# A change to a kernel

A Trainium2 kernel in raw Bass for eight cores. Each change is traced through the code before it is run; then its result is given, and at the end why.

## The inputs

From the reference program:

~~~python
D_MODEL = 1024
BATCH = 16
SEQ = 4096
DEPTH = 2
ATTN_WIDTH = D_MODEL // 2
ATTN_HEAD_DIM = 64
N_ATTN_HEADS = ATTN_WIDTH // ATTN_HEAD_DIM
Q_BLOCK = 128
SSM_WIDTH = D_MODEL // 4
SSM_GROUP_CH = 16
SSM_GROUPS = SSM_WIDTH // SSM_GROUP_CH
SSM_STATE = 64
POOL_WIDTH = D_MODEL // 4
POOL_WINDOWS = (2, 4, 8, 16)
POOL_GROUPS = len(POOL_WINDOWS)
POOL_CH = POOL_WIDTH // POOL_GROUPS
N_BRANCHES = 3
D_FF = 4 * D_MODEL
NORM_EPS = 1e-6
IN_SPLITS = (ATTN_WIDTH, ATTN_WIDTH, ATTN_WIDTH, N_ATTN_HEADS, SSM_WIDTH, POOL_WIDTH, N_BRANCHES * D_MODEL)
IN_COLS = sum(IN_SPLITS)
IN_OFFSETS = tuple(int(o) for o in np.cumsum(IN_SPLITS)[:-1])
def setup_inputs(seed: int = 0) -> dict:
    key = jax.random.key(seed)
    ks = jax.random.split(key, 32)
    f32 = jnp.float32
    L = DEPTH
    nrm = lambda k, shape, scale: jax.random.normal(k, shape, f32) * scale
    a_im_base = math.pi * jnp.arange(SSM_STATE, dtype=f32)
    return {
        'x': nrm(ks[0], (BATCH, SEQ, D_MODEL), 1.0),
        'mix_norm': 1.0 + nrm(ks[1], (L, D_MODEL), 0.02),
        'w_in': nrm(ks[2], (L, D_MODEL, IN_COLS), D_MODEL ** -0.5),
        'b_forget': jax.random.uniform(ks[3], (L, N_ATTN_HEADS), f32, 1.0, 5.0),
        'q_norm': 1.0 + nrm(ks[4], (L, ATTN_HEAD_DIM), 0.02),
        'k_norm': 1.0 + nrm(ks[5], (L, ATTN_HEAD_DIM), 0.02),
        'ssm_a_re': -0.5 + nrm(ks[6], (L, SSM_GROUPS, SSM_STATE), 0.01),
        'ssm_a_im': a_im_base + nrm(ks[7], (L, SSM_GROUPS, SSM_STATE), 0.01),
        'ssm_log_dt': jax.random.uniform(ks[8], (L, SSM_GROUPS), f32, math.log(1e-3), math.log(1e-1)),
        'ssm_b_re': nrm(ks[9], (L, SSM_GROUPS, SSM_STATE, SSM_GROUP_CH), (2 * SSM_GROUP_CH) ** -0.5),
        'ssm_b_im': nrm(ks[10], (L, SSM_GROUPS, SSM_STATE, SSM_GROUP_CH), (2 * SSM_GROUP_CH) ** -0.5),
        'ssm_c_re': nrm(ks[11], (L, SSM_GROUPS, SSM_GROUP_CH, SSM_STATE), SSM_STATE ** -0.5),
        'ssm_c_im': nrm(ks[12], (L, SSM_GROUPS, SSM_GROUP_CH, SSM_STATE), SSM_STATE ** -0.5),
        'ssm_d': nrm(ks[13], (L, SSM_WIDTH), 1.0),
        'w_glu': nrm(ks[14], (L, SSM_WIDTH, 2 * SSM_WIDTH), SSM_WIDTH ** -0.5),
        'pool_w': nrm(ks[15], (L, POOL_GROUPS, POOL_CH, POOL_CH), POOL_CH ** -0.5),
        'pool_scale': 1.0 + nrm(ks[16], (L, POOL_WIDTH), 0.02),
        'w_br_attn': nrm(ks[17], (L, ATTN_WIDTH, D_MODEL), ATTN_WIDTH ** -0.5),
        'w_br_ssm': nrm(ks[18], (L, SSM_WIDTH, D_MODEL), SSM_WIDTH ** -0.5),
        'w_br_pool': nrm(ks[19], (L, POOL_WIDTH, D_MODEL), POOL_WIDTH ** -0.5),
        'b_gate': nrm(ks[20], (L, N_BRANCHES * D_MODEL), 0.01),
        'w_out': nrm(ks[21], (L, D_MODEL, D_MODEL), D_MODEL ** -0.5),
        'mlp_norm': 1.0 + nrm(ks[22], (L, D_MODEL), 0.02),
        'w_up': nrm(ks[23], (L, D_MODEL, D_FF), D_MODEL ** -0.5),
        'w_down': nrm(ks[24], (L, D_FF, D_MODEL), D_FF ** -0.5),
    }
~~~

## The kernel

This version passes the check below. Parts that the changes do not touch are left out, as marked.

~~~python
import contextlib
import math
import numpy as np
import concourse.bass as bass
import concourse.mybir as mybir
from concourse.bass_utils import run_bass_kernel_spmd
F32 = mybir.dt.float32
BF16 = mybir.dt.bfloat16
ALU = mybir.AluOpType
AF = mybir.ActivationFunctionType
AX = mybir.AxisListType
D = 1024
DEPTH = 2
DFF = 4096
# ... lines 15 to 31 left out
        self.eng, self.idx, self.fn, self.deps, self.dma = eng, idx, fn, deps, dma
# ... lines 33 to 57 left out
    def op(self, eng, fn, reads=(), writes=(), dma=False):
        reads = [self._b(x) for x in reads]
        writes = [self._b(x) for x in writes]
        deps = {}
        for b in reads:
            if b.w is not None:
                deps[id(b.w)] = b.w
        for b in writes:
            if b.w is not None:
                deps[id(b.w)] = b.w
            for o in b.r.values():
                deps[id(o)] = o
        o = Op(eng, len(self.q[eng]), fn, list(deps.values()), dma)
        if dma:
            i = self.ndma[eng]
            self.ndma[eng] += 1
            o.sem = (eng, i % N_DMA_SEMS)
            o.semval = 16 * (i // N_DMA_SEMS + 1)
        self.q[eng].append(o)
        for b in reads:
            key = ("dma", eng, o.idx) if dma else eng
            b.r[key] = o
        for b in writes:
            b.w = o
            b.r = {}
        for d in o.deps:
            if not d.dma:
                d.needs_inc = True
        return o
    def dma(self, eng, out, in_, reads=(), writes=(), **kw):
        return self.op(eng, lambda e: e.dma_start(out=out, in_=in_, **kw), reads, writes, dma=True)
# ... lines 89 to 152 left out
class View:
# ... lines 154 to 159 left out
        self.seen = set()
# ... lines 161 to 163 left out
    def zone(self, off, end):
        pos = [int(off * 1024)]
        lim = int(end * 1024)
        def sb(name, shape, dtype, names=None):
            n = 1
            for d in shape[1:]:
                n *= d
            nb = n * (2 if dtype == BF16 else 4)
            nb = (nb + 31) // 32 * 32
            a = pos[0]
            pos[0] = a + nb
            assert pos[0] <= lim, (self.pfx, name, pos[0], lim)
            iv = (a, a + nb)
            self.ivs.append(iv)
            if names is None:
                self.gen.append(iv)
            else:
                for x in names:
                    self.special[x] = iv
            ap = self.c.arena[0:shape[0], a // 4:(a + nb) // 4]
            if dtype != F32:
                ap = ap.bitcast(dtype)
            ap = ap[:, 0:n]
            if len(shape) > 2:
                ks = ["a%d" % i for i in range(len(shape) - 1)]
                ap = ap.rearrange("p (" + " ".join(ks) + ") -> p " + " ".join(ks),
                                  **{k: d for k, d in zip(ks, shape[1:])})
            return ap
        return sb
    def resolve(self, names):
        out = []
        for n in names:
# ... lines 196 to 199 left out
            else:
                if n not in self.seen:
                    self.seen.add(n)
                    if n in self.special:
                        sn = self.c.snapshot([self.special[n]], self)
                    else:
                        if self.snap is None:
                            self.snap = self.c.snapshot(self.gen, self)
                        sn = self.snap
# ... lines 209 to 213 left out
    def op(self, eng, fn, reads=(), writes=(), dma=False):
        o = self.base.op(eng, fn, self.resolve(reads), self.resolve(writes), dma)
        self.last[("d",) + o.sem if dma else eng] = o
        return o
    def dma(self, eng, out, in_, reads=(), writes=(), **kw):
        return self.op(eng, lambda e: e.dma_start(out=out, in_=in_, **kw), reads, writes, dma=True)
# ... lines 220 to 226 left out
    def ps(self, bank, nb=1):
# ... lines 228 to 237 left out
def make_identity(s, ident, name="ident"):
    s.op("pool", lambda e: e.memset(ident[:], 1.0), writes=[name])
    s.op("pool", lambda e: e.affine_select(out=ident[:], in_=ident[:], pattern=[[-1, 128]],
                                           compare_op=ALU.is_equal, fill=0.0, base=0, channel_multiplier=1),
         reads=[name], writes=[name])
# ... lines 243 to 247 left out
def phase_a(c, l, NSEQ, S, x_d, P, scr, xname):
    s = View(c, f"a{l}.", {"pA0": [0], "pA1": [1], "pA2": [2], "pA3": [3], "pN0": [4], "pN1": [5], "pP": [6],
                           "pC": [7]})
    TT = 512
    NTS = S // TT
    NT = NSEQ * NTS
# ... lines 254 to 262 left out
    gcol = z("gcol", [128, 8], F32, ["gcol"])
# ... lines 264 to 266 left out
    ident = z("ident", [128, 128], BF16, ["ident"])
    identf = z("identf", [128, 128], F32, ["identf"])
# ... lines 269 to 279 left out
    hT = [h0, z("hT1", [128, 8, TT], BF16)]
# ... lines 281 to 296 left out
    mul, add, sub = ALU.mult, ALU.add, ALU.subtract
    def load(i):
        if i < NT:
            s.dma("sp", X[i % 2][:], x_d[:, i * TT:(i + 1) * TT].rearrange("(k p) t -> p k t", p=128),
                  reads=xname(i), writes=[f"X{i % 2}"])
    load(0)
    s.dma("act", gcol[:], P["mix_norm"][l].rearrange("(kc p) -> p kc", p=128), writes=["gcol"],
          allow_slow_non_contiguous=True)
# ... lines 305 to 317 left out
    for i, nm in ((0, "q_norm"), (1, "k_norm")):
# ... lines 319 to 328 left out
    def consts():
# ... lines 330 to 337 left out
    def make_mt():
        for g, w in enumerate(POOL_WINDOWS):
# ... lines 340 to 347 left out
            TT_(s, "pool", MT[:, g * 3 + 0, :], mtmp[:], identf[:], sub, ["mtmp", "identf"], ["MT"])
            TS(s, "dve", mrat[:], iot[:], 1.0, add, ["iot"], ["mrat"])
            s.op("dve", lambda e: e.reciprocal(out=mrat[:], in_=mrat[:]), reads=["mrat"], writes=["mrat"])
            TS(s, "dve", mrat[:], mrat[:], float(w), mul, ["mrat"], ["mrat"], scalar2=1.0, op1=ALU.max)
            TT_(s, "dve", mrat[:], mrat[:], mtmp[:], mul, ["mrat", "mtmp"], ["mrat"])
            TT_(s, "dve", MT[:, g * 3 + 2, :], mrat[:], identf[:], sub, ["mrat", "identf"], ["MT"])
# ... lines 354 to 357 left out
                 reads=["mtmp"], writes=["mtmp"])
            CP(s, "pool", MT[:, g * 3 + 1, :], mtmp[:], ["mtmp"], ["MT"])
    ctr = {"a": 0, "n": 0, "v": 0, "q": 0}
    def front(i):
        if i >= NT:
# ... lines 363 to 376 stand in the diff
        if i == 0:
            PN, pn = pA[0], "pA0"
        else:
            PN, pn = pN[ctr["n"] % 2], f"pN{ctr['n'] % 2}"
            ctr["n"] += 1
        MM(s, PN[:], onesf[:], A0[:], ["onesf", "acc0"], [pn])
        ACTF(s, lnx[:], PN[:], AF.Ln, [pn], ["lnx"], scale=1.0 / D, bias=EPS)
        ACTF(s, R[:], lnx[:], AF.Exp, ["lnx"], ["R"], scale=-0.5)
        yield
        H, hn = hT[i % 2], f"hT{i % 2}"
        for kc in range(8):
            s.op("dve", lambda e, kc=kc: e.scalar_tensor_tensor(
                out=H[:, kc, :], in0=Xt[:, kc, :], scalar=gcol[:, kc:kc + 1], in1=R[:], op0=mul, op1=mul),
                reads=[xn, "gcol", "R"], writes=[hn])
            yield
        s.dma("sp", scr["hT"][:, i * TT:(i + 1) * TT].rearrange("(k p) t -> p k t", p=128), H[:], reads=[hn],
              writes=[f"@hT{i}"])
        load(i + 2)
        yield
    def back(i):
        if i < 0 or i >= NT:
            return
        q_, tq = divmod(i, NTS)
# ... lines 400 to 420 left out
        for kc in range(2):
            for g in (2 * kc, 2 * kc + 1):
                po = 64 * (g % 2)
# ... lines 424 to 454 left out
        (i, isk, n, PA, pan, SQ, sn) = item
# ... lines 456 to 470 left out
    def do_slot(i, kind, n):
# ... lines 472 to 487 left out
        elif kind == "u":
# ... lines 489 to 492 left out
            CP(s, "act" if n == 0 else "dve", U[:, n],
# ... lines 494 to 498 left out
        elif kind == "f":
            for kc in range(8):
                MM(s, PA[:, 0:264], H[:, kc, 128 * n:128 * n + 128], win[:, kc, 1536:1800], ["winv", "winp", hn], [pan],
                   start=(kc == 0), stop=(kc == 7))
            TT_(s, "dve", fl[b][:, n, :], PA[:, 0:8], bfg[:], add, [pan, "bfg"], [f"fl{b}"])
            CP(s, "dve", ub[b][:, n, :], PA[:, 8:264], [pan], [f"ub{b}"])
        else:
            for kc in range(8):
                MM(s, PA[:], H[:, kc, 128 * n:128 * n + 128], win[:, kc, 1024:1536], ["winv", hn], [pan],
                   start=(kc == 0), stop=(kc == 7))
            CP(s, "act", vst[0][:, :, n, :], PA[:].rearrange("p (h c) -> p h c", h=8), [pan], ["vst"])
            if n == 3:
                s.dma("sp", scr["v"][q_, :, :, tq * 4:tq * 4 + 4, :].rearrange("h p j c -> p h (j c)"),
                      vst[0][:].rearrange("p h j c -> p h (j c)"), reads=["vst"], writes=[f"@v{q_}_{tq}"])
    def step(gens):
        for g in list(gens):
            try:
# ... lines 516 to 524 stand in the diff
        gens = [back(i - 1), front(i + 1)]
        if i < NT:
            for sl in slots(i):
                do_slot(*sl)
                if len(pend) > 1 or (pend and sl[1] == "u"):
                    norm(pend.pop(0))
# ... lines 531 to 533 left out
def make_scratch(nc, NSEQ, S):
    T = NSEQ * S
    QT = SSM_QT
    shapes = {
        "qT": ([NSEQ, 8, 64, S], BF16), "kT": ([NSEQ, 8, 64, S], BF16), "c3": ([NSEQ, 8, 3, S], BF16),
        "v": ([NSEQ, 8, 128, S // 128, 64], BF16), "hT": ([D, T], BF16), "h2T": ([D, T], BF16),
        "su": ([NSEQ, 16, 8, 16, S // QT, QT // 8], F32), "gy": ([NSEQ, 16, 8, 16, S // 8], BF16),
# ... lines 541 to 547 stand in the diff
PARAM_SHAPES = {
    "mix_norm": [DEPTH, D], "w_in": [DEPTH, D, INC], "b_forget": [DEPTH, NH], "q_norm": [DEPTH, DH],
    "k_norm": [DEPTH, DH], "ssm_a_re": [DEPTH, 16, 64], "ssm_a_im": [DEPTH, 16, 64], "ssm_log_dt": [DEPTH, 16],
    "ssm_b_re": [DEPTH, 16, 64, 16], "ssm_b_im": [DEPTH, 16, 64, 16], "ssm_c_re": [DEPTH, 16, 16, 64],
    "ssm_c_im": [DEPTH, 16, 16, 64], "ssm_d": [DEPTH, 256], "w_glu": [DEPTH, 256, 512],
    "pool_w": [DEPTH, 4, 64, 64], "pool_scale": [DEPTH, 256], "w_br_attn": [DEPTH, 512, D],
    "w_br_ssm": [DEPTH, 256, D], "w_br_pool": [DEPTH, 256, D], "b_gate": [DEPTH, 3 * D],
    "w_out": [DEPTH, D, D], "mlp_norm": [DEPTH, D], "w_up": [DEPTH, D, DFF], "w_down": [DEPTH, DFF, D],
# ... lines 556 to 558 left out
def TT_(s, eng, out, in0, in1, op, reads, writes):
    return s.op(eng, lambda e: e.tensor_tensor(out=out, in0=in0, in1=in1, op=op), reads, writes)
def TS(s, eng, out, in0, scalar1, op0, reads, writes, scalar2=None, op1=None):
    if op1 is None:
        return s.op(eng, lambda e: e.tensor_scalar(out=out, in0=in0, scalar1=scalar1, scalar2=None, op0=op0),
                    reads, writes)
    return s.op(eng, lambda e: e.tensor_scalar(out=out, in0=in0, scalar1=scalar1, scalar2=scalar2, op0=op0, op1=op1),
                reads, writes)
def ACTF(s, out, in_, func, reads, writes, scale=1.0, bias=None):
    if bias is None:
        return s.op("act", lambda e: e.activation(out=out, in_=in_, func=func, scale=scale), reads, writes)
    return s.op("act", lambda e: e.activation(out=out, in_=in_, func=func, scale=scale, bias=bias), reads, writes)
def CP(s, eng, out, in_, reads, writes):
    if eng == "act":
        return s.op("act", lambda e: e.copy(out=out, in_=in_), reads, writes)
    return s.op(eng, lambda e: e.tensor_copy(out=out, in_=in_), reads, writes)
def MM(s, out, lhsT, rhs, reads, writes, start=True, stop=True):
    return s.op("pe", lambda e: e.matmul(out, lhsT=lhsT, rhs=rhs, start=start, stop=stop), reads, writes)
def TR(s, out, in_, ident, reads, writes):
    return s.op("pe", lambda e: e.transpose(out=out, in_=in_, identity=ident), reads, writes)
# ... lines 579 to 592 left out
def run_gens(gens):
    gens = list(gens)
    while gens:
        for g in list(gens):
            try:
                next(g)
            except StopIteration:
                gens.remove(g)
def ssm_background(c, l, NSEQ, S, P, scr):
    s = View(c, f"g{l}.", {"bg0": [6], "bg1": [7]})
    bgp = [c.ps(6), c.ps(7)]
    sb = s.zone(66, 194)
    NTS = S // SSM_QT
    QT = SSM_QT
    JQ = QT // 64
    NQ = S // QT
    NS = S // 64
    NC8 = S // 8
    mul, add, sub = ALU.mult, ALU.add, ALU.subtract
    identf = sb("identf", [128, 128], F32)
    ident = sb("identb", [128, 128], BF16)
    acol = sb("acol", [128, 3, 8], F32)
# ... lines 615 to 620 stand in the diff
    RWr = sb("RWr", [128, 8, 65], F32)
    RWi = sb("RWi", [128, 8, 65], F32)
    tA = [[sb(f"tA{i}{j}", [128, 512], F32) for j in range(2)] for i in range(2)]
    bst = sb("bst", [128, 2, 8, 16], F32)
    bb = sb("bb", [128, 2, 8, 16], F32)
# ... lines 626 to 629 left out
    C0 = [sb(f"C0{i}", [128, 2, 128], BF16) for i in range(2)]
# ... lines 631 to 647 left out
    YS = [sb(f"YS{i}", [128, 2, QT], BF16) for i in range(2)]
    bk = [0]
    def bank():
        i = bk[0] % 2
        bk[0] += 1
# ... lines 653 to 659 stand in the diff
              P["ssm_log_dt"][l:l + 1, :].rearrange("o (k gl) -> o k gl", gl=2)[:, :, gl].partition_broadcast(64),
              writes=[f"acol2{gl}"], allow_slow_non_contiguous=True)
    for i in range(2):
# ... lines 663 to 679 stand in the diff
        TS(s, "dve", wglu[:, kc, 256:512], tA[0][kc][:, 256:512], 0.5, mul, [f"tA0{kc}"], ["wglu"])
    def setup():
        are, aim, dt = acol[:, 0, :], acol[:, 1, :], acol[:, 2, :]
        ardt, w, sn, cs, mag, t1, t2, den, cfr, cfi, nr = (sm[:, i, :] for i in range(11))
        ACTF(s, dt, dt, AF.Exp, ["acol20", "acol21"], ["acol"])
        TT_(s, "dve", ardt, are, dt, mul, ["acol", "acol0"], ["ardt"])
        TT_(s, "dve", w, aim, dt, mul, ["acol", "acol1"], ["w"])
        yield
        ACTF(s, mag, ardt, AF.Exp, ["ardt"], ["mag"])
        sincos(s, "dve", w, sn, cs, t1, t2, ["w"], "0")
# ... lines 690 to 692 left out
        TT_(s, "dve", abi, sn, mag, mul, ["sin0", "mag"], ["PW"])
        TS(s, "dve", nr, abr, -1.0, add, ["PW"], ["nr"])
        TT_(s, "dve", t1, are, are, mul, ["acol0", "sc10", "cos0"], ["ta"])
        TT_(s, "dve", t2, aim, aim, mul, ["acol1", "sc20", "cos0"], ["tb"])
        TT_(s, "dve", den, t1, t2, add, ["ta", "tb"], ["den"])
        s.op("dve", lambda e: e.reciprocal(out=den, in_=den), reads=["den"], writes=["den"])
        yield
        TT_(s, "dve", cfr, nr, are, mul, ["nr", "acol0", "acol1"], ["cfr"])
        TT_(s, "dve", t1, abi, aim, mul, ["PW", "acol0", "acol1"], ["ta"])
# ... lines 702 to 717 left out
        PB, pbn = bank()
        for part in range(2):
# ... lines 720 to 725 left out
        for part in range(2):
# ... lines 727 to 795 left out
        def mats(k):
            z = k % 2
            for part in range(2):
                PB, pbn = bank()
# ... lines 800 to 809 left out
            for gl in range(2):
                rr = slice(64 * gl, 64 * gl + 64)
                for half in range(2):
                    PB, pbn = bank()
                    if half == 0:
# ... lines 815 to 819 left out
                        for part in range(2):
                            MM(s, PB[:, 128:512], BP[z][rr, part, 56:64, :].rearrange("p e c -> p (e c)"),
                               wCA[z][rr, part, 0:24, :].rearrange("p e c -> p (e c)"), [f"BP{z}", f"wCA{z}"], [pbn],
                               start=False, stop=(part == 1))
                    else:
                        for part in range(2):
                            MM(s, PB[:], BP[z][rr, part, 56:64, :].rearrange("p e c -> p (e c)"),
                               wCA[z][rr, part, 24:56, :].rearrange("p e c -> p (e c)"), [f"BP{z}", f"wCA{z}"], [pbn],
                               start=(part == 0), stop=(part == 1))
                    yield
                    CP(s, "dve", wM[z][:, gl, 4 * half:4 * half + 4, :], PB[:].rearrange("p (d m) -> p d m", d=4),
                       [pbn], [f"wM{z}"])
# ... lines 832 to 834 left out
        yield from products(0)
        for k in range(8):
            gens = [mats(k)]
            if k + 1 < 8:
                gens.append(products(k + 1))
            while gens:
                for g in list(gens):
                    try:
                        next(g)
# ... lines 844 to 849 stand in the diff
                  scr["su"][q, 2 * gp:2 * gp + 2].rearrange("g t c Q x -> (t c) g (Q x)"),
                  reads=[f"@su{q}_{tq}_{2 * gp + g}" for tq in range(NTS) for g in range(2)], writes=[f"U_{gp}"])
        uv = U[:].rearrange("p g (Q m j) -> p g Q m j", Q=NQ, m=8)
        def loadbt(gp):
            s.dma("sp", wBT[gp % 2][:].rearrange("p a m n -> p (a m n)"), scr["wbt"][gp], reads=[f"@dbt{gp}"],
# ... lines 855 to 857 left out
        for _ in range(10):
            yield
        for gp in range(8):
            BTk, btn = wBT[gp % 2], f"wBT{gp % 2}"
            for gl in range(2):
                g = 2 * gp + gl
                for part in range(2):
                    for m in range(8):
                        MM(s, bgp[part][64 * gl:64 * gl + 64, gp * NS:(gp + 1) * NS],
                           BTk[:, part, m, 64 * gl:64 * gl + 64], uv[:, g, :, m, :], [f"U_{gp}", btn],
                           [f"bg{part}"], start=(m == 0), stop=(m == 7))
# ... lines 869 to 898 left out
    def outputs(q):
# ... lines 900 to 914 left out
        for _ in range(3):
# ... lines 916 to 934 left out
        def mms(g):
            z = (g // 2) % 2
            k, gl = divmod(g, 2)
# ... lines 938 to 968 left out
    def glu(q):
        T = U[:].rearrange("p (kc t) x -> p kc t x", kc=2)
# ... lines 971 to 973 left out
        for kc in range(2):
# ... lines 975 to 980 left out
        for _ in range(8):
            yield
        for Q in range(NQ):
            O, on = YS[Q % 2], f"YS{Q % 2}"
            for kc2 in range(2):
                B, bn = bank()
                A, an = bank()
                for (dstp, dn, off) in ((B, bn, 256), (A, an, 0)):
                    for kc in range(2):
                        MM(s, dstp[:, 0:QT], wglu[:, kc, off + 128 * kc2:off + 128 * kc2 + 128],
                           T[:, kc, :, Q * 64:(Q + 1) * 64], ["wglu"] + tn, [dn], start=(kc == 0), stop=(kc == 1))
                ACTF(s, sg[kc2][:], B[:, 0:QT], AF.Tanh, [bn], [f"sg{kc2}"], scale=0.5)
                yield
                s.op("dve", lambda e, kc2=kc2, A=A: e.scalar_tensor_tensor(
                    out=W_[kc2][:], in0=sg[kc2][:], scalar=1.0, in1=A[:, 0:QT], op0=add, op1=mul),
                    reads=[f"sg{kc2}", an], writes=[f"W_{kc2}"])
                CP(s, "pool", O[:, kc2, :].rearrange("p (j m t) -> p t m j", m=8, t=8),
                   W_[kc2][:].rearrange("p (t m j) -> p t m j", t=8, m=8), [f"W_{kc2}"], [on])
                yield
            s.dma("sp", scr["yssmT"][q, :, Q * QT:(Q + 1) * QT].rearrange("(kc p) t -> p kc t", p=128), O[:],
                  reads=[on], writes=[f"@ys{q}_{Q}"])
            yield
# ... lines 1003 to 1008 stand in the diff
        yield from glu(q)
SSM_QT = 512
def phase_b(c, l, NSEQ, S, P, scr, precast):
    s = View(c, f"b{l}.", {"pS0": [0, 1], "pS1": [2, 3], "pO0": [4], "pO1": [5]})
    NJ = S // 128
    NI = NJ // 4
    NTS = S // 512
    sb = s.zone(0, 66)
    ident = sb("ident", [128, 128], BF16)
    msk = sb("msk", [128, 256], BF16)
    vh = [sb(f"vh{i}", [128, NJ, 128], BF16) for i in range(2)]
    qT = [sb(f"qT{i}", [128, S], BF16) for i in range(2)]
    kT = [sb(f"kT{i}", [128, S], BF16) for i in range(2)]
# ... lines 1022 to 1024 left out
    oc_ = [sb(f"oc{i}", [128, 512], F32) for i in range(2)]
# ... lines 1026 to 1030 left out
    def load(g):
        if g >= len(heads):
            return
        q_, h = heads[g]
        b = g % 2
        s.dma("sp", kT[b][0:64, :], scr["kT"][q_, h], reads=[f"@k{q_}_{t}_{h // 2}" for t in range(NTS)],
              writes=[f"kT{b}"])
        s.dma("sp", qT[b][0:64, :], scr["qT"][q_, h], reads=[f"@q{q_}_{t}_{h // 2}" for t in range(NTS)],
              writes=[f"qT{b}"])
        s.dma("sp", qT[b][96:99, :], scr["c3"][q_, h], reads=[f"@c{q_}_{t}" for t in range(NTS)], writes=[f"qc{b}"])
# ... lines 1041 to 1051 stand in the diff
                                           fill=0.0, base=-128, channel_multiplier=-1), reads=["msk"], writes=["msk"])
    TS(s, "dve", msk[:], msk[:], -1.0, ALU.add, ["msk"], ["msk"], scalar2=1.0e30, op1=ALU.mult)
    LOOK = 2
    pairs = []
    for g, (q_, h) in enumerate(heads):
        for i4 in range(NI):
            for jp in range(2 * i4 + 2):
                pairs.append((g, q_, h, i4, jp))
    def stage1(t):
# ... lines 1061 to 1065 left out
        for u in range(2):
            j = 2 * jp + u
            jj = j - 4 * i4
            MM(s, PS[:, u * 512 + c0:u * 512 + 512], kT[b][:, j * 128:(j + 1) * 128],
               qT[b][:, i4 * 512 + c0:(i4 + 1) * 512], [f"qT{b}", f"kT{b}", f"qc{b}", f"kc{b}"], [psn], start=True,
               stop=(jj < 0))
            if jj >= 0:
                MM(s, PS[:, u * 512 + c0:u * 512 + jj * 128 + 128], ident[:], msk[:, 128 - 128 * u:256],
                   ["ident", "msk"], [psn], start=False, stop=True)
        ACTF(s, PT[:, :, c0:512], PS[:].rearrange("p (u x) -> p u x", u=2)[:, :, c0:512], AF.Exp, [psn], [ptn])
    def stage2(t):
# ... lines 1077 to 1081 left out
        for u in range(2):
            j = 2 * jp + u
            cb = 128 * max(0, j - 4 * i4)
            MM(s, PO[:, cb:512], vh[b][:, j, :], PT[:, u, cb:512], [ptn, f"vh{b}"], [pon],
               start=(j == 0), stop=(j == 4 * i4 + 3))
        if jp == 2 * i4 + 1:
            Y, yn = yb[gi % 2], f"yb{gi % 2}"
            OC, ocn = oc_[gi % 2], f"oc{gi % 2}"
            CP(s, "dve", OC[:], PO[:], [pon], [ocn])
            s.op("dve", lambda e: e.reciprocal(out=rc[:], in_=OC[64:128, :]), reads=[ocn], writes=["rc"])
            TT_(s, "dve", Y[:], OC[0:64, :], rc[:], ALU.mult, [ocn, "rc"], [yn])
            s.dma("pool", scr["yattnT"][q_, h * 64:(h + 1) * 64, i4 * 512:(i4 + 1) * 512], Y[:], reads=[yn],
# ... lines 1094 to 1102 stand in the diff
    done = 0
    alive = True
    pre = list(precast)
# ... lines 1106 to 1159 stand in the diff
    pbr = [c.ps(2), c.ps(3), c.ps(4)]
    po = [c.ps(5), c.ps(6)]
    pss = c.ps(7)
    mul, add, sub = ALU.mult, ALU.add, ALU.subtract
    def load(i):
        if i >= NT:
            return
        q_, tq = divmod(i, NTS)
        b = i % 2
        ts = slice(tq * TT, (tq + 1) * TT)
        s.dma("sp", hT[b][:], scr["hT"][:, i * TT:(i + 1) * TT].rearrange("(k p) t -> p k t", p=128),
              reads=[f"@hT{i}"], writes=[f"hT{b}"])
        s.dma("sp", yT[b][:, 0:4, :], scr["yattnT"][q_, :, ts].rearrange("(k p) t -> p k t", p=128),
              reads=[f"@ya{q_}_{h}_{tq}" for h in range(8)], writes=[f"ya{b}"])
        s.dma("sp", yT[b][:, 4:6, :], scr["yssmT"][q_, :, ts].rearrange("(k p) t -> p k t", p=128),
              reads=[f"@ys{q_}_{tq}"], writes=[f"ys{b}"])
        s.dma("sp", yT[b][:, 6:8, :], scr["ypoolT"][q_, :, ts].rearrange("(k p) t -> p k t", p=128),
              reads=[f"@yp{q_}_{tq}"], writes=[f"yp{b}"])
    def loadx(i):
        if i < NT:
            s.dma("sp", X[i % 2][:], x_d[:, i * TT:(i + 1) * TT].rearrange("(k p) t -> p k t", p=128),
                  reads=xname(i), writes=[f"X{i % 2}_{oc}" for oc in range(8)])
    wsrc = scr["wg"].rearrange("(k p) n -> p k n", p=128)
    wgd = [f"@wg{k}" for k in range(8)]
    def loadwg(m2):
        for b in range(3):
            o = b * D + 256 * m2
            s.dma("sp", wgs[m2][:, :, b, :], wsrc[:, :, o:o + 256], reads=wgd, writes=[f"wg{b}_{m2}"])
# ... lines 1188 to 1206 stand in the diff
    for hf in range(2):
        s.dma("sp", wout[:, :, 512 * hf:512 * hf + 512],
# ... lines 1209 to 1226 stand in the diff
        H, hn = hT[b2], f"hT{b2}"
        cs = slice(mc * 128, mc * 128 + 128)
        z = (i * 8 + mc) % 2
        Y = yT[b2]
        for b in range(3):
            PG, pgn = pg[ng[0] % 2], f"pg{ng[0] % 2}"
            ng[0] += 1
            for kc in range(8):
                MM(s, PG[:], wgs[mc // 2][:, kc, b, 128 * (mc % 2):128 * (mc % 2) + 128], H[:, kc, :], [f"wg{b}_{mc // 2}", hn], [pgn], start=(kc == 0),
                   stop=(kc == 7))
            G, gn = gt[b][z], f"gt{b}{z}"
            s.op("act", lambda e, G=G, PG=PG, b=b: e.activation(out=G[:], in_=PG[:], func=AF.Sigmoid, scale=1.0,
                                                                bias=bgc[:, b * 8 + mc:b * 8 + mc + 1]),
                 reads=[pgn, "bgc"], writes=[gn])
            wt, wn, k0, nk, yn = ((wba, "wba", 0, 4, f"ya{b2}"), (wbs, "wbs", 4, 2, f"ys{b2}"),
                                  (wbp, "wbp", 6, 2, f"yp{b2}"))[b]
            for kc in range(nk):
                MM(s, pbr[b][:], wt[:, kc, cs], Y[:, k0 + kc, :], [wn, yn], [f"pbr{b}"], start=(kc == 0),
# ... lines 1245 to 1247 left out
        TT_(s, "pool", g0[:], g0[:], g1[:], add, [f"gt0{z}", f"gt1{z}"], [f"gt0{z}"])
        TT_(s, "pool", mrg[b2][:, mc, :], g0[:], g2[:], add, [f"gt0{z}", f"gt2{z}"], [f"mrg{b2}"])
    def outp(i, oc):
# ... lines 1251 to 1253 left out
        for kc in range(8):
# ... lines 1255 to 1257 left out
        SQ, sn = sqx[oc % 2], f"sqx{oc % 2}"
# ... lines 1259 to 1275 left out
        for kc in kcs:
# ... lines 1277 to 1298 left out
def phase_mlp(c, l, T, x_d, scr, xout_d, hook):
    s = View(c, f"m{l}.", {"pu0": [0], "pu1": [1], "pu2": [2], "pu3": [3], "pd0": [4], "pd1": [5], "pd2": [6],
                           "pd3": [7]})
    TT = 512
    NT = T // TT
    z = s.zone(0, 66)
    hT = [z("hT0", [128, 8, TT], BF16, ["hT0"]), z("hT1", [128, 8, TT], BF16)]
    actT = z("actT", [128, 32, TT], BF16)
# ... lines 1307 to 1309 left out
    z = s.zone(70, 134)
    wup = [z(f"wup{g}", [128, 8, 512], BF16, [f"wup{g}"]) for g in range(8)]
    z = s.zone(134, 198)
    wdn = z("wdn", [128, 32, D], BF16)
    pu = [c.ps(i) for i in range(4)]
    pd = [c.ps(4 + i) for i in range(4)]
    def load(i):
        if i < NT:
            s.dma("sp", hT[i % 2][:], scr["h2T"][:, i * TT:(i + 1) * TT].rearrange("(k p) t -> p k t", p=128),
                  reads=[f"@h2_{i}"], writes=[f"hT{i % 2}"])
    def loadup(g):
        s.dma("sp", wup[g][:], scr["wup"].rearrange("(k p) n -> p k n", p=128)[:, :, 512 * g:512 * g + 512],
              reads=[f"@wup{k}" for k in range(8)], writes=[f"wup{g}"])
    load(0)
    for g in range(4):
        loadup(g)
    yield "pre"
# ... lines 1327 to 1336 stand in the diff
        for fc in range(32):
            Pb, pb = pu[fc % 4], f"pu{fc % 4}"
            for kc in range(8):
                MM(s, Pb[:], wup[fc // 4][:, kc, 128 * (fc % 4):128 * (fc % 4) + 128], H[:, kc, :],
                   [f"wup{fc // 4}", hn], [pb], start=(kc == 0), stop=(kc == 7))
            A, an = actT[:, fc, :], f"actT{fc}"
            R, rn = rl[fc % 3], f"rl{fc % 3}"
            ACTF(s, R[:], Pb[:], AF.Relu, [pb], [rn])
            TT_(s, "dve", A, R[:], Pb[:], ALU.mult, [pb, rn], [an])
    def down(i, post):
        ring = []
        def loadr(oc):
            z = nr[0] % NX
            nr[0] += 1
            s.dma("sp", xr[z][:], x_d[oc * 128:(oc + 1) * 128, i * TT:(i + 1) * TT], reads=[f"@xc{l}_{i}"],
                  writes=[f"xr{z}"])
            ring.append(z)
        for oc in range(4):
            loadr(oc)
        for oc in range(8):
# ... lines 1357 to 1363 stand in the diff
                  writes=[f"@x{l + 1}_{i}_{oc}"])
            if oc + 4 < 8:
                loadr(oc + 4)
            if post is not None:
                for _ in range(2):
                    if post is not None and next(post) == "main":
                        post = None
        if post is not None:
            upto(post, "main")
    for i in range(NT):
        up(i)
        load(i + 2)
        down(i, hook() if hook is not None and i == NT - 1 else None)
        yield i
def upto(gen, mark):
    for v in gen:
        if v == mark:
            return True
    return False
def precasts(l, P, scr):
    out = []
    for k in range(8):
        rr = slice(128 * k, 128 * k + 128)
# ... lines 1387 to 1393 stand in the diff
    for k in range(8):
        rr = slice(128 * k, 128 * k + 128)
        out.append((scr["wup"][rr, :], P["w_up"][l, rr, :], f"@wup{k}"))
    for k in range(8):
        rr = slice(512 * k, 512 * k + 512)
        out.append((scr["wdn"][rr, :], P["w_down"][l, rr, :], f"@wdn{k}"))
    if l + 1 < DEPTH:
        for k in range(8):
            rr = slice(128 * k, 128 * k + 128)
            out.append((scr["win"][rr, :], P["w_in"][l + 1, rr, 0:2056], f"@win{k}"))
    return out
def build_full(NSEQ, S, depth=DEPTH):
    T = NSEQ * S
    NT = T // 512
    nc = bass.Bass("TRN2", target_bir_lowering=False)
    x = nc.dram_tensor("x", [D, T], F32, kind="ExternalInput").ap()
    y = nc.dram_tensor("y", [D, T], F32, kind="ExternalOutput").ap()
    P = declare_params(nc)
    scr = make_scratch(nc, NSEQ, S)
    xa = scr["xa"]
    with contextlib.ExitStack() as es:
        c = Ctx(nc, es)
        nxt = [None]
        for l in range(depth):
            xin = x if l == 0 else xa
            def xname(i, l=l):
                return [f"@x{l}_{i}_{oc}" for oc in range(8)] if l else []
            a = nxt[0] if l else phase_a(c, l, NSEQ, S, xin, P, scr, xname)
# ... lines 1422 to 1433 stand in the diff
            upto(cgen, NT - 1)
            upto(m, "pre")
            upto(cgen, None)
            upto(m, None)
# ... lines 1438 to 1440 left out
def make_in_map(inputs, cid, NSEQ):
    x = np.asarray(inputs["x"], dtype=np.float32)
    S = x.shape[1]
    m = {"x": np.ascontiguousarray(x[cid * NSEQ:(cid + 1) * NSEQ].reshape(NSEQ * S, D).T)}
# ... lines 1445 to 1447 left out
def read_out(y, NSEQ, S):
    return np.asarray(y).T.reshape(NSEQ, S, D)
def kernel(**inputs):
    B, S, _ = np.asarray(inputs["x"]).shape
    NSEQ = B // NCORES
    key = (NSEQ, S)
    if key not in _NC_CACHE:
        _NC_CACHE[key] = build_full(NSEQ, S)
# ... lines 1456 to 1462 left out
~~~

## The check

Each version is built for the chip and then run in the instruction-level simulator with its race detector on. The run must end, and the outputs must be finite and agree with the reference within bounds. A version can fail by a data race, a semaphore race, a deadlock, NaN or inf, wrong values, a read of memory that it has not written, or a refusal by the build. The simulator fills memory that was never written with NaN and refuses most reads of bytes that still belong to an earlier tile.

## Change 1, to the kernel above

~~~diff
--- before.py
+++ after.py
@@ -363,14 +363,15 @@
             return
         Xt, xn = X[i % 2], f"X{i % 2}"
         A0, A1 = acc
+        ae = "dve" if l == 0 and i == 0 else "pool"
         for j in range(4):
             SQ, sn = sqx[0], "sqx"
             ACTF(s, SQ[:], Xt[:, 2 * j:2 * j + 2, :], AF.Square, [xn], [sn])
             if j == 0:
-                TT_(s, "pool", A0[:], SQ[:, 0, :], SQ[:, 1, :], add, [sn], ["acc0"])
+                TT_(s, ae, A0[:], SQ[:, 0, :], SQ[:, 1, :], add, [sn], ["acc0"])
             else:
-                TT_(s, "pool", A1[:], SQ[:, 0, :], SQ[:, 1, :], add, [sn], ["acc1"])
-                TT_(s, "pool", A0[:], A0[:], A1[:], add, ["acc0", "acc1"], ["acc0"])
+                TT_(s, ae, A1[:], SQ[:, 0, :], SQ[:, 1, :], add, [sn], ["acc1"])
+                TT_(s, ae, A0[:], A0[:], A1[:], add, ["acc0", "acc1"], ["acc0"])
             yield
         for _ in range(3):
             yield
@@ -516,9 +517,12 @@
                 next(g)
             except StopIteration:
                 gens.remove(g)
+    if l == 0:
+        load(1)
     yield from front(0)
     yield "main"
-    load(1)
+    if l:
+        load(1)
     consts()
     make_mt()
     for i in range(NT + 1):
@@ -541,7 +545,7 @@
         "yattnT": ([NSEQ, 512, S], BF16), "yssmT": ([NSEQ, 256, S], BF16), "ypoolT": ([NSEQ, 256, S], BF16),
         "xa": ([D, T], F32), "wm": ([8, 128, 2048], BF16), "wca": ([8, 128, 2048], BF16),
         "wbt": ([8, 128, 2048], BF16), "win": ([D, 2056], BF16), "wg": ([D, 3 * D], BF16), "wba": ([512, D], BF16),
-        "wbs": ([256, D], BF16), "wbr": ([256, D], BF16), "wout": ([D, D], BF16), "wup": ([D, DFF], BF16),
+        "wbs": ([256, D], BF16), "wbp": ([256, D], BF16), "wout": ([D, D], BF16), "wup": ([D, DFF], BF16),
         "wdn": ([DFF, D], BF16),
     }
     return {k: nc.dram_tensor("scr_" + k, shp, dt).ap() for k, (shp, dt) in shapes.items()}
@@ -615,6 +619,7 @@
     sm = sb("sm", [128, 11, 8], F32)
     R64 = sb("R64", [128, 6, 2, 8], F32)
     dcol = sb("dcol", [128, 16], F32)
+    pscol = sb("pscol", [128, 2], F32)
     wglu = sb("wglu", [128, 2, 512], BF16)
     PWr = sb("PWr", [128, 8, 65], F32)
     PWi = sb("PWi", [128, 8, 65], F32)
@@ -653,7 +658,7 @@
         return bgp[i], f"bg{i}"
     s.dma("sp", acol[:, 0, :], P["ssm_a_re"][l].rearrange("(k gl) n -> (gl n) k", gl=2), writes=["acol0"],
           allow_slow_non_contiguous=True)
-    s.dma("act", acol[:, 1, :], P["ssm_a_im"][l].rearrange("(k gl) n -> (gl n) k", gl=2), writes=["acol1"],
+    s.dma("sp", acol[:, 1, :], P["ssm_a_im"][l].rearrange("(k gl) n -> (gl n) k", gl=2), writes=["acol1"],
           allow_slow_non_contiguous=True)
     for gl in range(2):
         s.dma("sp", acol[64 * gl:64 * gl + 64, 2, :],
@@ -663,17 +668,20 @@
         s.op("dve", lambda e, i=i: e.memset(cn[i], 0.0), writes=[f"uf{i}"])
         s.op("dve", lambda e, i=i: e.memset(bz[i][:], 0.0), writes=[f"bz{i}"])
     for part, nm in ((0, "ssm_b_re"), (1, "ssm_b_im")):
-        s.dma("act", bst[:, part, :, :], P[nm][l].rearrange("(k gl) n c -> (gl n) k c", gl=2), writes=[f"bst{part}"])
+        s.dma("sp", bst[:, part, :, :], P[nm][l].rearrange("(k gl) n c -> (gl n) k c", gl=2), writes=[f"bst{part}"])
     for part, nm in ((0, "ssm_c_re"), (1, "ssm_c_im")):
         for gl in range(2):
             s.dma("sp", cn[part][16 * gl:16 * gl + 16, :, 64 * gl:64 * gl + 64],
                   P[nm][l].rearrange("(k gl) c n -> gl c k n", gl=2)[gl], writes=[f"uf{part}"])
     dsrc = P["ssm_d"][l].rearrange("(g c) -> c g", c=16)
     for tt in range(8):
-        s.dma("act", dcol[16 * tt:16 * tt + 16, :], dsrc, writes=[f"dcol{tt}"], allow_slow_non_contiguous=True)
+        s.dma("sp", dcol[16 * tt:16 * tt + 16, :], dsrc, writes=[f"dcol{tt}"], allow_slow_non_contiguous=True)
     for kc in range(2):
         s.dma("sp", tA[0][kc][:], P["w_glu"][l, kc * 128:(kc + 1) * 128, :], writes=[f"tA0{kc}"])
+    s.dma("sp", pscol[:], P["pool_scale"][l].rearrange("(kc p) -> p kc", p=128), writes=["pscol"],
+          allow_slow_non_contiguous=True)
     make_identity(s, ident, "identb")
+    yield "loaded"
     CP(s, "dve", identf[:], ident[:], ["identb"], ["identf"])
     for kc in range(2):
         TS(s, "dve", wglu[:, kc, 0:256], tA[0][kc][:, 0:256], 0.25, mul, [f"tA0{kc}"], ["wglu"])
@@ -844,6 +852,37 @@
                     except StopIteration:
                         gens.remove(g)
                 yield
+    def fold():
+        BD = bst[:].rearrange("p a k c -> p (a k c)").rearrange("p (a n) -> p a n", a=2)
+        BDT = C0[0]
+        wr = [tA[0][kc][:].bitcast(BF16) for kc in range(2)]
+        wp = [tA[1][kc][:].bitcast(BF16) for kc in range(2)]
+        s.op("dve", lambda e: e.memset(BD, 0.0), writes=["bst0", "bst1"])
+        for kc in range(2):
+            s.dma("pool", wr[kc], P["w_br_pool"][l, kc * 128:(kc + 1) * 128, :], writes=[f"tA0{kc}"])
+        for g in range(4):
+            o = 64 * (g % 2)
+            s.dma("sp", BD[o:o + 64, g // 2, o:o + 64], P["pool_w"][l, g], reads=["bst0", "bst1"], writes=[f"BD{g}"])
+        for _ in range(16):
+            yield
+        PB, pbn = bank()
+        for kc in range(2):
+            TR(s, PB[:, kc * 128:(kc + 1) * 128], BD[:, kc, :], identf[:],
+               ["bst0", "bst1", f"BD{2 * kc}", f"BD{2 * kc + 1}", "identf"], [pbn])
+        yield
+        for kc in range(2):
+            TS(s, "dve", BDT[:, kc, :], PB[:, kc * 128:(kc + 1) * 128], pscol[:, kc:kc + 1], mul, [pbn, "pscol"],
+               ["C00"])
+        yield
+        for kc in range(2):
+            for hf in range(2):
+                PB, pbn = bank()
+                MM(s, PB[:], BDT[:, kc, :], wr[kc][:, hf * 512:(hf + 1) * 512], ["C00", f"tA0{kc}"], [pbn])
+                yield
+                CP(s, "dve", wp[kc][:, hf * 512:(hf + 1) * 512], PB[:], [pbn], [f"tA1{kc}"])
+                yield
+            s.dma("sp", scr["wbp"][kc * 128:(kc + 1) * 128, :], wp[kc], reads=[f"tA1{kc}"], writes=[f"@wbp{kc}"])
+        yield
     def states(q):
         for gp in range(8):
             s.dma("pool", U[:, 2 * gp:2 * gp + 2, :],
@@ -1003,6 +1042,7 @@
         s.op("dve", lambda e: e.memset(W_[0][:, 0:1], 0.0), writes=unames + tn + ["W_0"])
     s.op("dve", lambda e: e.memset(sm[:, 0, 0:1], 0.0), reads=[f"dcol{tt}" for tt in range(8)], writes=["dcol", "ardt"])
     yield from setup()
+    yield from fold()
     for q in range(NSEQ):
         yield from states(q)
         yield from outputs(q)
@@ -1041,11 +1081,22 @@
         s.dma("sp", kT[b][64:67, :], scr["c3"][q_, h], reads=[f"@c{q_}_{t}" for t in range(NTS)], writes=[f"kc{b}"])
         s.dma("sp", vh[b][:, :, 0:64], scr["v"][q_, h], reads=[f"@v{q_}_{t}" for t in range(NTS)], writes=[f"vh{b}"])
     for i in range(2):
-        s.op("dve", lambda e, i=i: e.memset(qT[i][64:128, :], 0.0), writes=[f"qT{i}", f"qc{i}"])
-        s.op("dve", lambda e, i=i: e.memset(kT[i][64:128, :], 0.0), writes=[f"kT{i}", f"kc{i}"])
-        s.op("dve", lambda e, i=i: e.memset(qT[i][64:67, :], -1.0), writes=[f"qT{i}", f"qc{i}"])
-        s.op("dve", lambda e, i=i: e.memset(kT[i][96:99, :], 1.0), writes=[f"kT{i}", f"kc{i}"])
-        s.op("pool", lambda e, i=i: e.memset(vh[i][:], 1.0), writes=[f"vh{i}"])
+        for T_, nm, cm in ((qT, "qT", "qc"), (kT, "kT", "kc")):
+            for hf in range(2):
+                o = slice(hf * S // 2, (hf + 1) * S // 2)
+                s.op("pool", lambda e, i=i, T_=T_, o=o: e.memset(T_[i][64:128, o], 0.0), writes=[f"{nm}{i}", f"{cm}{i}"])
+                yield "init"
+        for hf in range(2):
+            o = slice(hf * NJ // 2, (hf + 1) * NJ // 2)
+            s.op("pool", lambda e, i=i, o=o: e.memset(vh[i][:, o], 1.0), writes=[f"vh{i}"])
+            yield "init"
+        for T_, nm, cm in ((qT, "qT", "qc"), (kT, "kT", "kc")):
+            r, v = (64, -1.0) if nm == "qT" else (96, 1.0)
+            for hf in range(2):
+                o = slice(hf * S // 2, (hf + 1) * S // 2)
+                s.op("dve", lambda e, i=i, T_=T_, o=o, r=r, v=v: e.memset(T_[i][r:r + 3, o], v),
+                     writes=[f"{nm}{i}", f"{cm}{i}"])
+                yield "init"
     make_identity(s, ident)
     s.op("pool", lambda e: e.memset(msk[:], 1.0), writes=["msk"])
     s.op("pool", lambda e: e.affine_select(out=msk[:], in_=msk[:], pattern=[[1, 256]], compare_op=ALU.is_ge,
@@ -1094,9 +1145,10 @@
                   writes=[f"@ya{q_}_{h}_{i4}"])
             if i4 == NI - 1:
                 load(g + 2)
-    yield "pre"
+    yield "consts"
     load(0)
     load(1)
+    yield "pre"
     bg = ssm_background(c, l, NSEQ, S, P, scr)
     nb = len(pairs)
     n_steps = BG_STEPS if S == 4096 else 1
@@ -1106,54 +1158,59 @@
     for t in range(nb + LOOK):
         if t < nb:
             stage1(t)
-        while alive and (done < (t + 1) * n_steps / nb):
+        while alive and (done < 1 or done < (t - BG_DELAY) * n_steps / nb):
             try:
                 next(bg)
                 done += 1
             except StopIteration:
                 alive = False
+                while pre:
+                    dst, srcw, nm = pre.pop(0)
+                    s.dma("pool", dst, srcw, writes=[nm])
+                yield "bgdone"
         if pre and t % 16 == 8:
             dst, srcw, nm = pre.pop(0)
             s.dma("pool", dst, srcw, writes=[nm])
         if t >= LOOK:
             stage2(t - LOOK)
-    for _ in bg:
-        pass
-    for dst, srcw, nm in pre:
-        s.dma("pool", dst, srcw, writes=[nm])
+    if alive:
+        for _ in bg:
+            pass
+        for dst, srcw, nm in pre:
+            s.dma("pool", dst, srcw, writes=[nm])
+        yield "bgdone"
 BG_STEPS = 600
+BG_DELAY = 32
 def phase_c(c, l, NSEQ, S, x_d, xout_d, P, scr, xname):
     s = View(c, f"c{l}.", {"pg0": [0], "pg1": [1], "pbr0": [2], "pbr1": [3], "pbr2": [4], "po0": [5], "po1": [6],
                            "pss": [7]})
     TT = 512
     NTS = S // TT
     NT = NSEQ * NTS
-    z = s.zone(0, 70)
-    hT = [z(f"hT{i}", [128, 8, TT], BF16) for i in range(2)]
-    yT = [z(f"yT{i}", [128, 8, TT], BF16) for i in range(2)]
+    z0 = s.zone(0, 70)
+    def z(name, shape, dt, names=None):
+        return z0(name, shape, dt, names or [name])
+    hT = [None, z("hT1", [128, 8, TT], BF16)]
+    yT = [None, z("yT1", [128, 8, TT], BF16, ["ya1", "ys1", "yp1"])]
     gt = [[z(f"gt{b}{i}", [128, TT], F32) for i in range(2)] for b in range(3)]
     mrg = [z(f"mrg{i}", [128, 8, TT], BF16) for i in range(2)]
     sqx = [z(f"sqx{i}", [128, TT], F32) for i in range(2)]
     acc = z("acc", [128, TT], F32)
     lnx = z("lnx", [128, TT], F32)
     R = z("R", [128, TT], F32)
+    h2 = z("h2", [128, 8, TT], BF16)
     z = s.zone(70, 194)
     wgs = [None] + [z(f"wg{m}", [128, 8, 3, 256], BF16) for m in range(1, 4)]
     wout = z("wout", [128, 8, D], BF16)
     X = [z(f"X{i}", [128, 8, TT], F32) for i in range(2)]
-    h2 = z("h2", [128, 8, TT], BF16)
+    hT[0] = z("hT0", [128, 8, TT], BF16)
+    yT[0] = z("yT0", [128, 8, TT], BF16)
     wba = z("wba", [128, 4, D], BF16)
     wbs = z("wbs", [128, 2, D], BF16)
     wbp = z("wbp", [128, 2, D], BF16)
-    wbr = z("wbr", [128, 2, D], BF16)
     bgc = z("bgc", [128, 24], F32)
     gcol = z("gcol", [128, 8], F32)
-    ident = z("ident", [128, 128], BF16)
-    identf = z("identf", [128, 128], F32)
     onesf = z("onesf", [128, 128], F32)
-    BD = z("BD", [128, 2, 128], F32)
-    BDT = z("BDT", [128, 2, 128], BF16)
-    pscol = z("pscol", [128, 2], F32)
     z = s.zone(194, 206)
     wgs[0] = z("wg0", [128, 8, 3, 256], BF16, [f"wg{b}_0" for b in range(3)])
     pg = [c.ps(0), c.ps(1)]
@@ -1188,19 +1245,13 @@
     loadwg(0)
     yield "pre"
     load(0)
-    s.dma("act", wba[:], scr["wba"].rearrange("(k p) n -> p k n", p=128), reads=["@wba"], writes=["wba"])
-    s.dma("act", wbs[:], scr["wbs"].rearrange("(k p) n -> p k n", p=128), reads=["@wbs"], writes=["wbs"])
-    s.dma("act", bgc[:], P["b_gate"][l].rearrange("(n p) -> p n", p=128), writes=["bgc"],
+    s.dma("sp", wba[:], scr["wba"].rearrange("(k p) n -> p k n", p=128), reads=["@wba"], writes=["wba"])
+    s.dma("sp", bgc[:], P["b_gate"][l].rearrange("(n p) -> p n", p=128), writes=["bgc"],
           allow_slow_non_contiguous=True)
-    s.dma("act", gcol[:], P["mlp_norm"][l].rearrange("(kc p) -> p kc", p=128), writes=["gcol"],
+    s.dma("sp", wbs[:], scr["wbs"].rearrange("(k p) n -> p k n", p=128), reads=["@wbs"], writes=["wbs"])
+    s.dma("sp", wbp[:], scr["wbp"].rearrange("(k p) n -> p k n", p=128), reads=["@wbp0", "@wbp1"], writes=["wbp"])
+    s.dma("sp", gcol[:], P["mlp_norm"][l].rearrange("(kc p) -> p kc", p=128), writes=["gcol"],
           allow_slow_non_contiguous=True)
-    s.dma("act", pscol[:], P["pool_scale"][l].rearrange("(kc p) -> p kc", p=128), writes=["pscol"],
-          allow_slow_non_contiguous=True)
-    s.op("dve", lambda e: e.memset(BD[:], 0.0), writes=["BD"])
-    for g in range(4):
-        o = 64 * (g % 2)
-        s.dma("act", BD[o:o + 64, g // 2, o:o + 64], P["pool_w"][l, g], reads=["BD"], writes=[f"BD{g}"])
-    s.dma("act", wbr[:], scr["wbr"].rearrange("(k p) n -> p k n", p=128), reads=["@wbr"], writes=["wbr"])
     for m2 in range(1, 4):
         loadwg(m2)
     loadx(0)
@@ -1209,18 +1260,9 @@
               scr["wout"].rearrange("(k p) n -> p k n", p=128)[:, :, 512 * hf:512 * hf + 512], reads=["@wout0", "@wout1"],
               writes=[f"wout{hf}"])
     loadx(1)
+    yield "weights"
     load(1)
     s.op("dve", lambda e: e.memset(onesf[:], 1.0), writes=["onesf"])
-    make_identity(s, ident)
-    CP(s, "dve", identf[:], ident[:], ["ident"], ["identf"])
-    for kc in range(2):
-        TR(s, pss[:, kc * 128:(kc + 1) * 128], BD[:, kc, :], identf[:], ["BD", f"BD{2 * kc}", f"BD{2 * kc + 1}", "identf"], ["pss"])
-        s.op("act", lambda e, kc=kc: e.activation(out=BDT[:, kc, :], in_=pss[:, kc * 128:(kc + 1) * 128], func=AF.Copy,
-                                                  scale=pscol[:, kc:kc + 1]), reads=["pss", "pscol"], writes=["BDT"])
-    for kc in range(2):
-        for hf in range(2):
-            MM(s, po[hf][:], BDT[:, kc, :], wbr[:, kc, hf * 512:(hf + 1) * 512], ["BDT", "wbr"], [f"po{hf}"])
-            CP(s, "act" if hf else "dve", wbp[:, kc, hf * 512:(hf + 1) * 512], po[hf][:], [f"po{hf}"], ["wbp"])
     ng = [0]
     def mcs(i, mc):
         b2 = i % 2
@@ -1327,10 +1369,10 @@
     for g in range(4, 8):
         loadup(g)
     load(1)
-    for f4 in range(8):
-        s.dma("sp", wdn[:, 4 * f4:4 * f4 + 4, :],
-              scr["wdn"][512 * f4:512 * f4 + 512, :].rearrange("(k p) n -> p k n", p=128), reads=[f"@wdn{f4}"],
-              writes=[f"wdn{f4}"])
+    for cb in range(4):
+        o = slice(256 * cb, 256 * cb + 256)
+        s.dma("sp", wdn[:, :, o], scr["wdn"].rearrange("(k p) n -> p k n", p=128)[:, :, o],
+              reads=[f"@wdn{k}" for k in range(8)], writes=[f"wdn{cb}"])
     nr = [0]
     def up(i):
         H, hn = hT[i % 2], f"hT{i % 2}"
@@ -1357,7 +1399,7 @@
             z = ring[oc]
             Pb, pb = pd[oc % 4], f"pd{oc % 4}"
             for fc in range(32):
-                MM(s, Pb[:], wdn[:, fc, oc * 128:(oc + 1) * 128], actT[:, fc, :], [f"actT{fc}", f"wdn{fc // 4}"], [pb],
+                MM(s, Pb[:], wdn[:, fc, oc * 128:(oc + 1) * 128], actT[:, fc, :], [f"actT{fc}", f"wdn{oc // 2}"], [pb],
                    start=(fc == 0), stop=(fc == 31))
             TT_(s, "dve", xr[z][:], Pb[:], xr[z][:], ALU.add, [pb, f"xr{z}"], [f"xr{z}"])
             s.dma("sp", xout_d[oc * 128:(oc + 1) * 128, i * TT:(i + 1) * TT], xr[z][:], reads=[f"xr{z}"],
@@ -1387,7 +1429,6 @@
         out.append((scr["wg"][rr, :], P["w_in"][l, rr, 2056:5128], f"@wg{k}"))
     out.append((scr["wba"], P["w_br_attn"][l], "@wba"))
     out.append((scr["wbs"], P["w_br_ssm"][l], "@wbs"))
-    out.append((scr["wbr"], P["w_br_pool"][l], "@wbr"))
     for k in range(2):
         rr = slice(512 * k, 512 * k + 512)
         out.append((scr["wout"][rr, :], P["w_out"][l, rr, :], f"@wout{k}"))
@@ -1422,12 +1463,23 @@
             if not l:
                 upto(a, "main")
             b = phase_b(c, l, NSEQ, S, P, scr, precasts(l, P, scr))
-            upto(a, NT - 2)
-            upto(b, "pre")
+            NTS = S // 512
+            upto(a, 0)
+            mark = "init"
+            for i in range(1, NT - 1):
+                upto(a, i)
+                for _ in range(4 if S == 4096 else 40):
+                    if mark == "init":
+                        mark = next(b)
+                if i == NT - 2:
+                    while mark != "consts":
+                        mark = next(b)
+                    upto(b, "pre")
             upto(a, None)
             cgen = phase_c(c, l, NSEQ, S, xin, xa, P, scr, xname)
+            upto(b, "bgdone")
+            upto(cgen, "weights")
             upto(b, None)
-            upto(cgen, "pre")
             m = phase_mlp(c, l, T, xa, scr, y if l == depth - 1 else xa, None if l == depth - 1 else (
                 lambda l=l: nxt.__setitem__(0, phase_a(c, l + 1, NSEQ, S, xa, P, scr, lambda i: [
                     f"@x{l + 1}_{i}_{oc}" for oc in range(8)])) or nxt[0]))
~~~

### Trace

1. Hunks in order.
- `front`: the adds of tile 0, layer 0 move to `dve` (`acc0`, `acc1`).
- `load(1)` moves ahead of `front(0)` for `l == 0` (`X1`).
- Scratch `wbr` is replaced by `wbp`.
- `pscol` is added in zone (66, 194); parameter loads go to `sp`; `yield "loaded"`.
- `fold()`: reuses `bst`, `C0[0]`, `tA`, banks 6 and 7; writes `@wbp0/1`; runs after `setup()`.
- `phase_b`: memsets split, zero fills on `pool`; marks `init`, `consts`, `pre`, `bgdone`; `BG_DELAY`.
- `phase_c`: `hT0`, `yT0` move to zone (70, 194), `h2` to (0, 70); zone (0, 70) gets special names; the fold block goes; mark `weights`.
- `wdn` is loaded by column blocks, names `wdn0..3`.
- Driver: new interleaving of `a`, `b`, `cgen`.

2. Engine move and `load(1)`. `op` makes dependencies from names whatever the engine, so `acc0` orders the `dve` adds before the matmul and before the later `pool` writes. `front(0)` ends in `load(2)` into `X0`; `X1` is still loaded once.

3. `fold()`, shapes. `bst` holds 2·8·16 = 256 fp32, viewed [128, 2, 128]. `tA` of 512 fp32 becomes 1024 bf16, one row of `w_br_pool`. That load casts fp32 to bf16 and is on `pool`; the Trainium skill, DMA: Bandwidth & Descriptors, ties casting to the GpSimd queue. `pool_w` to `BD` and `wp` to `scr["wbp"]` keep their dtype on `sp`. The transpose is fp32 with `identf` into fp32 PSUM; the matmul is bf16 by bf16, 512 columns, one bank. The arithmetic equals the removed block: transpose, per-partition `pscol` scale, product.

4. `fold()`, order. The memset writes `bst0`, `bst1`, so it follows the readers in `setup()`. The four `BD` DMAs read those names, and `TR` reads `BD0..3`. Banks alternate: transposes on bank x, then (kc 0, hf 0) on y, (0, 1) on x, whose write of `pbn` follows the `TS` reads. `wp[kc]` is stored after both copies through `tA1{kc}`. Are `C00`, `tA0{kc}`, `tA1{kc}` the names used elsewhere? `tA0{kc}` is printed for the `w_glu` load; the users of `C0` and `tA[1]` are left out.

5. Is `bst` or `wglu` still needed? `wglu` is built from `tA[0]` before `setup()`, and the casting DMA writes `tA0{kc}` after those reads. `fold()` starts once `setup()` is exhausted, so all eight `mats(k)` are issued.

6. Split memsets. Per buffer i: 4 zero fills, 2 `vh` fills, 4 constant fills, 20 yields in all. The `dve` fill of rows 64:67 shares `qT{i}`, `qc{i}` with the `pool` zero fill, so it lands after. `load(g)` writes `qc`, `kc`, `vh` after these by name. Start partitions 64 and 96 are unchanged; lambdas bind `i, T_, o, r, v` as defaults.

7. Driver counts. NSEQ = 2, NT = 16. Trips i = 1..5 take 4 `init` each, 20; at i = 6 `next(b)` builds `ident`, `msk` and returns `consts`. At i = 14, `upto(b, "pre")` issues `load(0)`, `load(1)`: heads of sequence 0, whose scratch (tiles 0 to 7) was issued by then. Do the early memsets, from `a` step 1, hit live bytes of phase A? Zone (0, 66) of `b` was already initialised at `NT - 2`, before `upto(a, None)`. The earlier start still collides with anything A holds there and touches anew between steps 1 and 14, such as one-time staging. A's zones are in lines 254 to 296, left out.

8. Background pacing. Pairs per head: sum of 2·i4 + 2 for i4 = 0..7 = 72; 16 heads give nb = 1152. At t = 0, `done < 1` runs to `loaded`; then target (t − 32)·600/1152, at t = 1153 about 583. Formerly the target passed 600. `fold()` adds 16 + 2 + 8 + 1 = 27 yields. If the total exceeds 583, `alive` holds and `bgdone` comes after the loop; otherwise it comes inside. The total cannot be formed. Either branch drains `pre` before the yield, and 72 slots at `t % 16 == 8` cover the at most 36 precasts, so `@wba`, `@wbs`, `@wg*`, `@wout*`, `@wbp*`, `@ys*` all have writers before `upto(cgen, "weights")`.

9. Early phase C loads with attention still running. `loadwg(0)` writes zone (194, 206), outside `b` (0, 66) and `g` (66, 194). `hT0`, `yT0`, `wba`, `wbs`, `wbp`, `bgc`, `gcol`, `wgs[1..3]`, `X`, `wout` all sit in (70, 194), inside the finished background's zone; the generic snapshot is taken at `load(0)`, after `bgdone`. Nothing in (0, 70) is touched before `weights`; those names are special, snapshotted at first use after `upto(b, None)`, with `ya1, ys1, yp1` matching `load(1)`. The first printed PSUM use follows `weights`.

10. Does `load(0)` read `yattnT` before it is written? It reads `@ya0_{h}_0`, h = 0..7. Head 7, i4 = 0 finishes at pair 7·72 + 1 = 505, issued at t = 507. The background ends no earlier than its yields allow: t = 507 would need a total under 248. Printed yields in `glu` alone give 2·(8 + 8·5) = 96, `fold` 27, `states` 20 or more, with `setup` and `outputs` besides; `BG_STEPS = 600` puts the total near 600, so `bgdone` falls near t = 1150. The writers are issued and the names order them.

11. Special names against use. `gt{b}{z}`, `mrg{b2}`, `hT1` match. The names used for `acc`, `lnx`, `R`, `h2` are left out; a mismatch would fall to the generic snapshot, taken early. First touches follow the matmul chain that overwrites banks after phase B.

12. Space. Zone (0, 70): hT1 8192, yT1 8192, gt 12288, mrg 16384, sqx 4096, acc/lnx/R 6144, h2 8192 = 63488 of 71680. Zone (70, 194): wgs 36864, wout 16384, X 32768, hT0 8192, yT0 8192, wba 8192, wbs 4096, wbp 4096, bgc 96, gcol 32, onesf 512 = 119424 of 126976. `pscol` adds 32 bytes to the background zone, whose total cannot be formed.

13. Removed `upto(cgen, "pre")`: the `weights` call passes it. Removed block: `pss`, `po` first writes now resolve through their bank names; `wbp` gets its writer in the new DMA. The line that creates `m` is unchanged, and `upto(cgen, NT - 1)` resumes at `load(1)`.

14. `wdn`. Block cb covers columns 256·cb onward for all 32 k and reads all `@wdn0..7`. oc = 0, 1 read columns 0:256, `wdn0`; oc = 4 reads 512:640, `wdn2`; oc = 7 reads 896:1024, `wdn3`. Runs are 512 bytes, 4096 over 16 engines, well under the descriptor limit.

15. Weighing. No printed line yields a fault. The riskiest new access is `load(0)` of phase C issued inside phase B, closed by `reads=[f"@ya{q_}_{h}_{tq}" ...]` with the count in step 10 and by `hT[0] = z("hT0", ...)` in zone (70, 194). Open points, all in omitted lines, are the early memsets over A's zones, the names for `C0` and `tA[1]`, and the 32 bytes of `pscol`; a race would be the likeliest of them. The version should pass.

Verdict before the run: it passes the check (chance of passing: 66 in 100).

### Result

The version failed with a data race.

~~~text
RaceCondition: Serialization hazard (Pool instruction with Q7 core 0 writing SBUF partitions 64-79 then Pool instruction with Q7 core 4 writing SBUF partitions 64-79): the earlier instruction is Pool instruction #66 and engine Pool is only synchronized with Pool instructions through #65 when the current instruction issues; two Q7 cores both reading, or both writing, the same 16 SBUF partitions at the same time can corrupt data and hang the Pool engine (seen on trn2 hardware). Make the Pool engine wait for the earlier instruction's completion before it issues the current one.
Earlier instruction:
I-93241 :  PL Memset out=[dt.bfloat16@arena_set+6769024:[[105472, 64], [1, 2048]]] mode=Const constant=0  update:S[es_pool]++1
Current instruction:
I-93243 :  PL TensorTensor out=[dt.float32@arena_set+31264:[[52736, 128], [1, 512]]] in=[dt.float32@arena_set+30240:[[52736, 128], [1, 512]], dt.float32@arena_set+30752:[[52736, 128], [1, 512]]] op=AluOpType.add  update:S[es_pool]++1
~~~

## Trying a fix

The message's earlier instruction, Pool #66, writes 64 partitions from partition 64, 2048 bf16 each. Its offset less 64 × 105472 is 18816 elements, byte 37632: the second half of `kT0`, which starts at 33536. In a Pool compute instruction core 0 serves the operand's start partition, so core 0 writes 64-79. The current one, the `acc0` add of `front`, covers 128 partitions, so core 4 writes 64-79. It shares no name with the fill, and Pool has waited only through #65. The change's `"pool"` fill of `T_[i][64:128, o]` set this off. A repair can supply a wait or one core mapping. Starting the fill at partition 0 gives every core its own partitions, in either order, and keeps the fill on Pool. The printed `vh` fill already covers all 128.

~~~diff
--- before.py
+++ after.py
@@ -1085,5 +1085,5 @@
             for hf in range(2):
                 o = slice(hf * S // 2, (hf + 1) * S // 2)
-                s.op("pool", lambda e, i=i, T_=T_, o=o: e.memset(T_[i][64:128, o], 0.0), writes=[f"{nm}{i}", f"{cm}{i}"])
+                s.op("pool", lambda e, i=i, T_=T_, o=o: e.memset(T_[i][:, o], 0.0), writes=[f"{nm}{i}", f"{cm}{i}"])
                 yield "init"
         for hf in range(2):
~~~

With the fill on partitions 0 to 127, core 4 writes 64-79 in both instructions. Rows 0:64 are newly zeroed, but `load(g)` overwrites them and is ordered behind the fill by `qT{b}` and `kT{b}`; the constant fills still follow by name. No space is added. The fill now also touches rows 0:64 of whatever phase A held in those bytes, and the early start over its left-out zones, or a later fault, may still show. Chance of passing: 77 in 100.

The patched version passed the check.

The run confirms the cure: the fill keeps its place on Pool, and each core meets only its own partitions, so no wait is added. It also zeroes rows 0:64. The try names the current instruction the `acc0` add as a fact; that rests on left-out lines, since the `acc1` add has the same form. The early start passed, though the patched version was not run on a chip.

## Why change 1 failed

The deciding rule comes from the message: two Pool instructions in which different cores both write, or both read, the same 16 partitions need a wait or an explicit drain between them, even on different bytes, and `op` recorded none for these two, which share no name. Before the change these fills ran on `dve`, so the adds, on `pool` already, had no such neighbour.

The message cites corruption and hangs on trn2. The Trainium skill, GPSIMD Engine Reference, warns that consecutive Pool instructions are no barrier. This kernel was not run on a chip.

The trace in hindsight. Step 6 visited the line and closed it with "Start partitions 64 and 96 are unchanged". The range was unchanged, but the engine was not. The step checked ordering by name against `dve` and `load(g)`, and did not look at the fill's neighbours on the Pool queue.

Step 7 counted "4 `init` each" per trip, which sets the fourth fill just ahead of phase A's next Pool work, but it asked only about overlapping bytes. The printed `[64:128, o]` on `pool`, beside full-height adds with `ae = "pool"` and no common name in `reads` or `writes`, showed the unordered pair.

Step 15's "No printed line yields a fault" is therefore false. Its open point about the early memsets over A's zones brought no fault in the patched version, whose fills cover more rows. In step 8 the last target is 583.85, so `done` can reach 584; the threshold "exceeds 583" still holds, because a total of 583 ends inside the loop and 584 does not. Both space sums in step 12 hold.

To carry over. When an instruction is moved to `pool`, or Pool work is interleaved with another phase, list the Pool instructions issued next to it and their start partitions. Where the starts differ so that different cores both write, or both read, the same 16 partitions, check that a wait or an explicit drain stands between the two, even where the bytes differ; in this kernel a shared name that at least one of the two writes supplies a wait.
